# A change to a kernel

A Trainium2 kernel in Tile for eight cores. Each change is traced through the code before it is run; then its result is given, and at the end why.

## The inputs

From the reference program:

~~~python
D_MODEL = 1024
BATCH = 1
SEQ = 512
DEPTH = 1
PLE_DIM = 256
D_MIX = D_MODEL
CONV_CH = D_MIX // 2
CONV_GROUPS = 8
CONV_WIDTH = 31
ATTN_WIDTH = D_MIX - CONV_CH
HEAD_DIM = 64
N_HEADS = ATTN_WIDTH // HEAD_DIM
ROT_DIM = HEAD_DIM // 4
ROPE_THETA = 500000.0
MOBA_BLOCK = 256
MOBA_TOPK = 3
Q_CHUNK = 16
N_GROUPS = 4
EXPERTS_PER_GROUP = 8
N_EXPERTS = N_GROUPS * EXPERTS_PER_GROUP
TOPK_IN_GROUP = 2
D_EXPERT = D_MODEL // 4
IN_COLS = 2 * CONV_CH + 3 * ATTN_WIDTH
EPS = 1e-6
kernel_name = 'hymba_conformer_moba_hmoe_block'
_drawn_inputs = setup_float32
def setup_float32(seed: int = 0) -> dict:
    key = jax.random.key(0)
    ks = jax.random.split(key, 24)
    f32 = jnp.float32
    nrm = lambda k, shape, s: jax.random.normal(k, shape, f32) * s
    L = DEPTH
    return {
        'x': nrm(ks[0], (BATCH, SEQ, D_MODEL), 1.0),
        'p': nrm(ks[1], (DEPTH, BATCH, SEQ, PLE_DIM), 1.0),
        'g_mix': 1.0 + nrm(ks[2], (L, D_MODEL), 0.02),
        'w_in': nrm(ks[3], (L, D_MODEL, IN_COLS), D_MODEL ** -0.5),
        'w_dw': nrm(ks[4], (L, CONV_WIDTH, CONV_CH), CONV_WIDTH ** -0.5),
        'b_dw': nrm(ks[5], (L, CONV_CH), 0.02),
        'conv_ln_g': 1.0 + nrm(ks[6], (L, CONV_CH), 0.02),
        'conv_ln_b': nrm(ks[7], (L, CONV_CH), 0.02),
        'beta_conv': 1.0 + nrm(ks[8], (L, CONV_CH), 0.02),
        'beta_attn': 1.0 + nrm(ks[9], (L, ATTN_WIDTH), 0.02),
        'w_out': nrm(ks[10], (L, D_MIX, D_MODEL), D_MIX ** -0.5),
        'g_ffn': 1.0 + nrm(ks[11], (L, D_MODEL), 0.02),
        'w_group': nrm(ks[12], (L, D_MODEL, N_GROUPS), D_MODEL ** -0.5),
        'b_group': nrm(ks[13], (L, N_GROUPS), 0.01),
        'w_erouter': nrm(ks[14], (L, N_GROUPS, D_MODEL, EXPERTS_PER_GROUP), D_MODEL ** -0.5),
        'b_erouter': nrm(ks[15], (L, N_GROUPS, EXPERTS_PER_GROUP), 0.01),
        'w_gate': nrm(ks[16], (L, N_EXPERTS, D_MODEL, D_EXPERT), D_MODEL ** -0.5),
        'w_up': nrm(ks[17], (L, N_EXPERTS, D_MODEL, D_EXPERT), D_MODEL ** -0.5),
        'w_down': nrm(ks[18], (L, N_EXPERTS, D_EXPERT, D_MODEL), D_EXPERT ** -0.5),
        'g_ple': 1.0 + nrm(ks[19], (L, D_MODEL), 0.02),
        'w_ple_gate': nrm(ks[20], (L, D_MODEL, D_MODEL), D_MODEL ** -0.5),
        'b_ple_gate': nrm(ks[21], (L, D_MODEL), 0.02),
        'w_ple_proj': nrm(ks[22], (L, PLE_DIM, D_MODEL), PLE_DIM ** -0.5),
        'g_final': 1.0 + nrm(ks[23], (D_MODEL,), 0.02),
    }
def setup_float32(seed=0):
    import zlib
    import numpy as np
    out = dict(_drawn_inputs(seed))
    spreads = {}
    factors = {'conv_ln_g': 10.525,
     'conv_ln_b': 11.102,
     'beta_conv': 11.3,
     'beta_attn': 10.546,
     'b_group': 31.334,
     'b_erouter': 34.079,
     'g_ple': 64.0,
     'b_ple_gate': 64.0,
     'g_final': 8.495,
     'g_ffn': 4.983}
    for name, (base, spread) in spreads.items():
        noise = np.random.default_rng([zlib.crc32(name.encode()), seed]).standard_normal(out[name].shape)
        drawn = base * np.exp(spread * noise) if base else spread * noise
        out[name] = __import__('jax').numpy.asarray(drawn.astype(out[name].dtype))
    for name, factor in factors.items():
        out[name] = (out[name] * factor).astype(out[name].dtype)
    return out
def setup_inputs():
    return {k: jnp.asarray(v).astype(jnp.bfloat16) for k, v in setup_float32(0).items()}
~~~

## The kernel

This version passes the check below. Lines that stand in the diff are not repeated here, as marked.

~~~python
import numpy as np
import concourse.bass as bass
from concourse import mybir
F32 = mybir.dt.float32
BF = mybir.dt.bfloat16
H16 = mybir.dt.float16
ALU = mybir.AluOpType
AF = mybir.ActivationFunctionType
AX = mybir.AxisListType
CORES = ("core_a", "core_b", "hbm")
def input_shard_spec():
    return {
# ... lines 13 to 21 stand in the diff
    inv = np.power(np.float32(500000.0), -np.arange(0, 16, 2, dtype=np.float32) / 16)
    ang = pos[:, None] * inv[None, :]
    c, s = np.cos(ang).T, np.sin(ang).T
    C = np.ones((80, 512), np.float32)
    S = np.zeros((80, 512), np.float32)
    for b in (0, 64):
        C[b:b + 8] = c
        C[b + 8:b + 16] = c
        S[b:b + 8] = -s
        S[b + 8:b + 16] = s
    C[0:64] *= 0.125
    S[0:64] *= 0.125
    return np.stack([C, S], 1).astype(np.float16)
def kernel(tc, ins, outs):
    nc = tc.nc
    from contextlib import ExitStack
# ... lines 38 to 49 stand in the diff
        if name in TMP:
            return tm.tile(shape, dt, name=name, tag="t")
        if name in EARLY:
            if "ea" not in pools:
                pools["ea"] = tc.alloc_tile_pool(name="ea", bufs=1)
            return pools["ea"].tile(shape, dt, name=name, **k)
        if name in LATE:
            if "la" not in pools:
                pools["ea"].release()
                pools["la"] = tc.alloc_tile_pool(name="la", bufs=1, reuse_waits="tile")
            return pools["la"].tile(shape, dt, name=name, **k)
        return sb.tile(shape, dt, name=name, **k)
    def P(shape=(128, 512), dt=F32, name="bank"):
        return ps.tile(list(shape), dt, name=name, tag="bank")
    V, S, G, PE, SY = nc.vector, nc.scalar, nc.gpsimd, nc.tensor, nc.sync
# ... lines 65 to 82 stand in the diff
        SY.dma_start(out=xa[:, t, :], in_=xv[:, t, :])
    pcol = T([128, 5, 8], BF, "pcol")
    def pload(i, n):
        src = ins[n][0] if len(ins[n].shape) == 2 else ins[n][:]
        SY.dma_start(out=pcol[:, i, :], in_=src.rearrange("(p k) -> p k", k=8))
    pload(0, "g_mix")
    wi = T([128, 8, 5, 64], BF, "wi")
# ... lines 90 to 98 stand in the diff
    for i, n in enumerate(("conv_ln_g", "conv_ln_b", "beta_conv", "beta_attn")):
        SY.dma_start(out=ccol[:, i, :], in_=ins[n][0].rearrange("(p a) -> p a", a=4))
    xo = T([64, 1024], BF, "xo")
    SY.dma_start(out=xo[:], in_=x[bass.ds(pid * 64, 64), :])
    po = T([64, 256], BF, "po")
# ... lines 104 to 111 stand in the diff
    SY.dma_start(out=wrg[:], in_=ins["w_group"][0].rearrange("(p k) g -> p k g", k=8))
    for i, n in ((1, "g_ffn"), (2, "g_ple"), (3, "g_final"), (4, "b_ple_gate")):
        pload(i, n)
# ... lines 115 to 130 stand in the diff
                    pattern=[[-1, 128]], channel_multiplier=1)
    wz = T([128, 512], BF, "wz")
    V.memset(wz[:], 0.0)
    onesf = T([128, 128], F32, "onesf")
    V.memset(onesf[:], 1.0)
    onesb = T([128, 1], BF, "onesb")
    V.memset(onesb[:], 1.0)
    mhalf = T([128, 4], F32, "mhalf")
    V.memset(mhalf[:], -0.5)
    scr1 = T([128, 1], F32, "scr1")
    G.tensor_tensor(scr1[:], onesf[:, 0:1], mhalf[:, 0:1], op=ALU.pow)
    idb = T([128, 128], BF, "idb")
# ... lines 143 to 150 stand in the diff
    S.activation(scr2[:], mhalf[:, 0:1], AF.Exp)
    def warm(n, w=512):
# ... lines 153 to 280 stand in the diff
        return t.unsqueeze(1).to_broadcast([t.shape[0], n, 64])
    def stat(sq, n, dst_ps, ones):
        for r in range(n):
            PE.matmul(dst_ps, sq[:, r, :], ones, start=(r == 0), stop=(r == n - 1))
    def rpow(pp, n, eps, name):
        m = T([64, 1], F32, name + "m")
        V.tensor_scalar(m[:], pp, 1.0 / n, eps, op0=ALU.mult, op1=ALU.add)
        r = T([64, 1], F32, name + "r")
        G.tensor_tensor(r[:], m[:], mhalf[0:64, 0:1], op=ALU.pow)
        return r
    def bcast(r, K, name):
        d = T([64, 64], F32, name + "d")
        V.tensor_scalar(d[:], ident[0:64, 0:64], r[:], None, op0=ALU.mult)
        b = P([K, 64])
        PE.matmul(b[:], onesf[0:64, 0:K], d[:], start=True, stop=True)
        return b
    def ccolb(i):
        return ccol[:, i, :].unsqueeze(2).to_broadcast([128, 4, 64])
    mix = T([128, 8, 64], H16, "mix")
    onesh = T([128, 128], H16, "onesh")
    V.memset(onesh[:], 1.0 / 512)
    pmn = P([128, 64])
    for r in range(4):
# ... lines 304 to 309 stand in the diff
    stat(ysq, 4, pv_[:], onesb[:])
    lr = rpow(pv_[:], 512, 1e-6, "lr")
    lrb = bcast(lr, 128, "lr_")
    z = T([128, 4, 64], F32, "z")
    V.tensor_tensor(yc[:], yc[:], ccolb(0), op=ALU.mult)
    V.tensor_tensor(z[:], yc[:], bcn(lrb[:], 4), op=ALU.mult)
    V.tensor_tensor(z[:], z[:], ccolb(1), op=ALU.add)
    tz = T([128, 4, 64], F32, "tz")
    S.activation(tz[:], z[:], AF.Tanh, scale=0.5)
    cu = T([128, 4, 64], F32, "cu")
    V.scalar_tensor_tensor(cu[:], tz[:], 1.0, z[:], op0=ALU.add, op1=ALU.mult)
    csq = T([128, 4, 64], BF, "csq")
    S.activation(csq[:], cu[:], AF.Square, scale=0.5)
    V.scalar_tensor_tensor(cu[:], cu[:], 0.5, ccolb(2), op0=ALU.mult, op1=ALU.mult)
    pc = P([64, 1])
    stat(csq, 4, pc[:], onesb[:])
# ... lines 326 to 338 stand in the diff
            for r in range(4):
# ... lines 340 to 347 stand in the diff
    poT = T([128, 2, 64], BF, "poT")
    tp = P([128, 2, 64], BF)
    for k in range(2):
# ... lines 351 to 369 stand in the diff
    pxa = wout(1)
    rab = bcast(ra, 128, "ra_")
    rabs = T([128, 64], F32, "rabs")
    V.tensor_copy(rabs[:], rab[:])
# ... lines 374 to 396 stand in the diff
    V.tensor_reduce(gneg[:], lg[:, 0:4], axis=AX.X, op=ALU.max, negate=True)
    gex = T([64, 4], F32, "gex")
    gsum = T([64, 1], F32, "gsum")
    S.activation(gex[:], lg[:, 0:4], AF.Exp, bias=gneg[:], accum_out=gsum[:])
    gm = T([64, 4], F32, "gm")
    V.tensor_scalar(gm[:], lg[:, 0:4], gneg[:], 0.0, op0=ALU.add, op1=ALU.is_lt)
    em = T([64, 4, 8], F32, "em")
    V.scalar_tensor_tensor(em[:], gm[:].unsqueeze(2).to_broadcast([64, 4, 8]), -1e30,
                           lg[:, 4:36].rearrange("p (g e) -> p g e", g=4), op0=ALU.mult, op1=ALU.add)
    emf = em[:].rearrange("p g e -> p (g e)")
    top = T([64, 8], F32, "top")
    V.max(top[:], emf)
    nt = T([64, 1], F32, "nt")
    V.tensor_scalar(nt[:], top[:, 0:1], -1.0, None, op0=ALU.mult)
    ex = T([64, 32], F32, "ex")
    S.activation(ex[:], emf, AF.Exp, bias=nt[:])
    e2 = T([64, 1], F32, "e2")
    S.activation(e2[:], top[:, 1:2], AF.Exp, bias=nt[:])
    den = T([64, 1], F32, "den")
# ... lines 416 to 481 stand in the diff
    V.tensor_tensor(x3g[:], x3[:], colbc(2), op=ALU.mult)
    p3 = P([64, 1])
    stat(sq3, 8, p3[:], onesb[:])
    r3 = rpow(p3[:], 1024, 1e-6, "r3")
    r3b = bcast(r3, 128, "r3_")
    p_t = P([128, 8, 64])
    for d in range(8):
        for k in range(8):
            PE.matmul(p_t[:, d, :], wpg[:, k, :].rearrange("p (m k) -> p k m", k=8)[:, d, :], x3g[:, k, :], start=(k == 0), stop=(k == 7))
    lt = T([128, 8, 64], F32, "lt")
    r3s = T([128, 64], F32, "r3s")
    V.tensor_copy(r3s[:], r3b[:])
    V.tensor_tensor(lt[:], p_t[:], bcn(r3s[:], 8), op=ALU.mult)
    V.tensor_tensor(lt[:], lt[:], colbc(4), op=ALU.add)
    S.activation(lt[:], lt[:], AF.Tanh, scale=0.5)
    V.scalar_tensor_tensor(lt[:], lt[:], 1.0, pp[:], op0=ALU.add, op1=ALU.mult)
    x4 = T([128, 8, 64], F32, "x4")
    V.tensor_tensor(x4[:], x3[:], lt[:], op=ALU.add)
    sq4 = T([128, 8, 64], BF, "sq4")
    S.activation(sq4[:], x4[:], AF.Square)
    p4 = P([64, 1])
    stat(sq4, 8, p4[:], onesb[:])
    r4 = rpow(p4[:], 1024, 1e-6, "r4")
    x4g = T([128, 8, 64], F32, "x4g")
    V.tensor_tensor(x4g[:], x4[:], colbc(3), op=ALU.mult)
    fo = T([64, 1024], BF, "fo")
    fov = fo[:].rearrange("p (m k) -> p k m", k=8)
    for h in range(2):
        tp = P([64, 512])
        for k in range(4):
            PE.transpose(tp[:, k * 128:(k + 1) * 128], x4g[:, h * 4 + k, :], ident[:])
        if h:
# ... lines 514 to 534 stand in the diff
~~~

## The check

Each version is built for the chip and then run in the instruction-level simulator with its race detector on. The run must end, and the outputs must be finite and agree with the reference within bounds. A version can fail by a data race, a semaphore race, a deadlock, NaN or inf, wrong values, a read of memory that it has not written, or a refusal by the build. The simulator fills memory that was never written with NaN and refuses most reads of bytes that still belong to an earlier tile. Tile gives a tile its slot at its first write; tiles of one tag take their slots in the order in which the code first writes them, while other ready work may be reordered; a deadlock over slots is found when the kernel is built.

## Change 1, to the kernel above

~~~diff
--- before.py
+++ after.py
@@ -13,9 +13,6 @@
         "p": (None, None, CORES, None),
         "w_dw": (None, None, CORES),
         "b_dw": (None, CORES),
-        "w_gate": (None, CORES, None, None),
-        "w_up": (None, CORES, None, None),
-        "w_down": (None, CORES, None, None),
     }
 def _rope_tables():
     pos = np.arange(512, dtype=np.float32)
@@ -38,12 +35,12 @@
     with ExitStack() as es:
         sb = es.enter_context(tc.sbuf_pool(name="sb", bufs=1))
         ps = es.enter_context(tc.psum_pool(name="ps", bufs=8))
-        tm = es.enter_context(tc.sbuf_pool(name="tm", bufs=10))
+        tm = es.enter_context(tc.sbuf_pool(name="tm", bufs=8))
         with tc.manual_schedule():
             _body(tc, nc, ins, outs, sb, ps, tm)
 TMP = {"t1", "t2", "th", "yc", "ysq", "z", "tz", "cu", "csq", "asq", "sq2", "sq3", "lt", "sq4", "x4g", "x2g", "tg0", "tg1", "ug0", "ug1", "gb0", "gb1"}
-EARLY = {"xa", "wi", "w16", "wrot", "hT", "dg", "tab", "junk", "PT0", "PT1", "PT2", "PT3", "pr0", "pr1", "pr2", "pr3", "U2", "dr0", "dr1", "dr2", "dr3"}
-LATE = {"wpg", "hid", "ysd0", "ysd1", "x3", "x4", "fo", "x3g"}
+EARLY = {"xa", "wi", "qkr", "hT", "dg", "tab", "junk0", "junk1", "PT", "pr0", "pr1", "pr2", "pr3", "U2", "dr0", "dr1", "dr2", "dr3"}
+LATE = {"yb", "sT", "hg0", "hg1", "se0", "se1", "se2", "se3", "hd0", "hd1", "ysd0", "ysd1", "ysd2", "ysd3", "x3", "x4", "fo", "x3g"}
 def _body(tc, nc, ins, outs, sb, ps, tm):
     pools = {}
     def T(shape, dt, name, **k):
@@ -65,18 +62,21 @@
     out = outs[0]
     yr = T([128, 4, 64], H16, "yr")
     ar = T([128, 4, 64], H16, "ar")
-    hr = T([128, 8, 8, 64], BF, "hr")
-    gr = T([4, 8, 64], H16, "gr")
-    er = [T([128, 8, 4, 64], BF, f"er{i}") for i in range(2)]
+    hr = T([128, 4, 1024], BF, "hr")
+    ge = T([128, 4, 4], H16, "ge")
+    er = [T([128, 1024], BF, f"er{i}") for i in range(4)]
     fr = T([64, 8, 1024], BF, "fr")
-    shared = [t[:] for t in (yr, ar, hr, gr, er[0], er[1], fr)]
-    with tc.collective(replica_groups=[list(range(8))], shared_outs=shared, sems=7) as cc:
-        _main(tc, nc, ins, out, T, P, V, S, G, PE, SY, cc, yr, ar, hr, gr, er, fr)
+    shared = [t[:] for t in (yr, ar, hr, ge, *er, fr)]
+    with tc.collective(replica_groups=[list(range(8))], shared_outs=shared, sems=9) as cc:
+        _main(tc, nc, ins, out, T, P, V, S, G, PE, SY, cc, yr, ar, hr, ge, er, fr)
     pools["la"].release()
-def _main(tc, nc, ins, out, T, P, V, S, G, PE, SY, cc, yr, ar, hr, gr, er, fr):
+def _main(tc, nc, ins, out, T, P, V, S, G, PE, SY, cc, yr, ar, hr, ge, er, fr):
     sems = cc.sems
     pid = nc.sync.partition_id()
     x = ins["x"][0]
+    prB = T([32, 64], BF, "prB")
+    SY.dma_start(out=prB[0:31, :], in_=ins["w_dw"][0])
+    SY.dma_start(out=prB[31:32, :], in_=ins["b_dw"][:, :])
     xa = T([128, 4, 1024], BF, "xa")
     xv = x.rearrange("(t p) d -> p t d", p=128)
     for t in range(4):
@@ -90,9 +90,6 @@
     wv = ins["w_in"][0].rearrange("(p k) (c n) -> p k c n", k=8, c=5)
     for c in (0, 1, 2, 3, 4):
         SY.dma_start(out=wi[:, :, c, :], in_=wv[:, :, c, bass.ds(pid * 64, 64)])
-    prB = T([32, 64], BF, "prB")
-    SY.dma_start(out=prB[0:31, :], in_=ins["w_dw"][0])
-    SY.dma_start(out=prB[31:32, :], in_=ins["b_dw"][:, :])
     tab = T([80, 2, 512], H16, "tab")
     SY.dma_start(out=tab[:], in_=nc.inline_tensor(_rope_tables(), "rope")[:, :, :])
     ccol = T([128, 4, 4], BF, "ccol")
@@ -104,8 +101,7 @@
     SY.dma_start(out=po[:], in_=ins["p"][0, 0])
     wo = T([128, 8, 1024], BF, "wo")
     wov = ins["w_out"][0].rearrange("(h p a) d -> h p a d", h=2, a=4)
-    for h in range(2):
-        SY.dma_start(out=wo[:, 4 * h:4 * h + 4], in_=wov[h])
+    SY.dma_start(out=wo[:, 0:4], in_=wov[0])
     wr = T([128, 4, 8, 8], BF, "wr")
     SY.dma_start(out=wr[:], in_=ins["w_erouter"][0].rearrange("g (p k) e -> p g k e", k=8))
     wrg = T([128, 8, 4], BF, "wrg")
@@ -115,16 +111,19 @@
     brow = T([1, 36], BF, "brow")
     SY.dma_start(out=brow[:, 0:4], in_=ins["b_group"][:, :])
     SY.dma_start(out=brow[:, 4:36], in_=ins["b_erouter"][:, :, :].rearrange("o g e -> o (g e)"))
-    wpp = T([128, 2, 1024], BF, "wpp")
-    SY.dma_start(out=wpp[:], in_=ins["w_ple_proj"][0].rearrange("(k p) n -> p k n", p=128))
     wg = T([128, 4, 8, 256], BF, "wg")
     wu = T([128, 4, 8, 256], BF, "wu")
     wd = T([128, 4, 2, 1024], BF, "wd")
-    def load_e(dst, n, es, k):
+    wpg = T([128, 8, 1024], BF, "wpg")
+    wpp = T([128, 2, 1024], BF, "wpp")
+    def load_e(dst, n, es):
+        k = dst.shape[2]
         for e in es:
-            SY.dma_start(out=dst[:, e], in_=ins[n][0, e].rearrange("(p k) n -> p k n", k=k) if k == 8 else
-                         ins[n][0, e].rearrange("(k p) n -> p k n", p=128))
-    load_e(wg, "w_gate", range(4), 8)
+            w = ins[n][0, bass.ds(pid + 8 * e, 1)]
+            SY.dma_start(out=dst[:, e], in_=w.rearrange("o (p k) n -> p (o k) n", k=k))
+    def hold(dst):
+        V.memset(dst, 0.0)
+    SY.dma_start(out=wo[:, 4:8], in_=wov[1])
     ident = T([128, 128], F32, "ident")
     G.memset(ident[:], 0.0)
     G.affine_select(out=ident[:], in_=ident[:], compare_op=ALU.not_equal, fill=1.0, base=0,
@@ -143,8 +142,15 @@
     V.tensor_copy(idb[:], ident[:])
     idh = T([128, 128], H16, "idh")
     V.tensor_copy(idh[:], ident[:])
-    wrot = T([128, 8, 128], H16, "wrot")
-    V.memset(wrot[:], 0.0)
+    perm = T([128, 80], H16, "perm")
+    V.memset(perm[:], 0.0)
+    for b in (0, 64):
+        V.tensor_copy(perm[:, b:b + 8], idh[:, b + 8:b + 16])
+        V.tensor_copy(perm[:, b + 8:b + 16], idh[:, b:b + 8])
+    cmask = T([128, 128], BF, "cmask")
+    G.memset(cmask[:], 0.0)
+    G.affine_select(out=cmask[:], in_=cmask[:], compare_op=ALU.is_ge, fill=-1e30, base=0,
+                    pattern=[[-1, 128]], channel_multiplier=1)
     U2 = T([128, 286], H16, "U2")
     V.memset(U2[0:64, 0:30], 0.0)
     scr2 = T([128, 1], F32, "scr2")
@@ -153,128 +159,159 @@
         b = P()
         for _ in range(n):
             PE.matmul(b[:, 0:w], wz[:, 0:128], wz[:, 0:w], start=True, stop=True)
-    warm(9)
+    warm(5)
+    wdw = T([128, 32], F32, "wdw")
+    pB_ps = P([64, 32], BF)
+    PE.transpose(pB_ps[:], prB[:], idb[0:32, 0:32])
+    V.tensor_copy(wdw[0:64], pB_ps[:])
+    S.copy(wdw[64:128], pB_ps[:])
+    warm(6)
+    dg = T([128, 31, 128], H16, "dg")
+    def diag(j, eng):
+        eng.tensor_scalar(dg[:, j, :], (ident if eng is G else idh)[:], wdw[:, j:j + 1], 0.5, op0=ALU.mult, op1=ALU.mult)
+    for j in range(0, 4):
+        diag(j, G)
+    for j in range(16, 22):
+        diag(j, V)
     hT = T([128, 8, 512], H16, "hT")
     junk = [T([128, 1024], BF, f"junk{i}") for i in range(2)]
-    ssq = T([128, 4], F32, "ssq")
+    ssq = T([128, 8], F32, "ssq")
     rstd = T([128, 4], F32, "rstd")
-    w16 = T([128, 8, 320], H16, "w16")
     wif = wi[:].rearrange("p k c n -> p k (c n)")
     def norm_stat(t):
-        if t % 2 == 0:
+        if t < 3:
             S.activation(junk[0][:], xa[:, t, :], AF.Square, scale=1.0 / 32, accum_out=ssq[:, t:t + 1])
         else:
-            V.scalar_tensor_tensor(junk[1][:], xa[:, t, :], 1.0 / 1024, xa[:, t, :], op0=ALU.mult, op1=ALU.mult, accum_out=ssq[:, t:t + 1])
+            S.activation(junk[0][:, 0:512], xa[:, t, 0:512], AF.Square, scale=1.0 / 32, accum_out=ssq[:, t:t + 1])
+            V.scalar_tensor_tensor(junk[1][:, 0:512], xa[:, t, 512:1024], 1.0 / 1024, xa[:, t, 512:1024], op0=ALU.mult, op1=ALU.mult, accum_out=ssq[:, 4:5])
     def norm_r(t):
-        V.tensor_scalar(ssq[:, t:t + 1], ssq[:, t:t + 1], 1e-6, None, op0=ALU.add)
+        V.tensor_scalar(ssq[:, t:t + 1], ssq[:, t:t + 1], 1e-6 if t < 3 else ssq[:, 4:5], None if t < 3 else 1e-6, op0=ALU.add,
+                        **({} if t < 3 else dict(op1=ALU.add)))
         G.tensor_tensor(rstd[:, t:t + 1], ssq[:, t:t + 1], mhalf[:, 0:1], op=ALU.pow)
-    def norm_t(t):
         dr = T([128, 128], H16, f"dr{t}")
         V.tensor_scalar(dr[:], idh[:], rstd[:, t:t + 1], None, op0=ALU.mult)
+        return dr
+    def norm_t(t, dr):
         xk = xa[:, t, :].rearrange("p (m k) -> p k m", k=8)
+        cs = slice(t * 128, (t + 1) * 128)
         for h in range(2):
             tp = P([128, 4, 128])
             for k in range(4):
                 PE.matmul(tp[:, k, :], xk[:, h * 4 + k, :], dr[:], start=True, stop=True)
-            if h:
-                V.tensor_copy(hT[:, 4:8, t * 128:(t + 1) * 128], tp[:])
+            if h == 0 or t < 2:
+                V.tensor_tensor(hT[:, 4 * h:4 * h + 4, cs], tp[:], pcol[:, 0, 4 * h:4 * h + 4].unsqueeze(2).to_broadcast([128, 4, 128]), op=ALU.mult)
             else:
-                S.copy(hT[:, 0:4, t * 128:(t + 1) * 128], tp[:])
-    def wscale(c0, c1):
-        V.tensor_tensor(w16[:, :, c0:c1], wif[:, :, c0:c1], pcol[:, 0, :].unsqueeze(2).to_broadcast([128, 8, c1 - c0]), op=ALU.mult)
+                for k in range(4):
+                    S.activation(hT[:, 4 * h + k, cs], tp[:, k, :], AF.Copy, scale=gmf[:, 4 * h + k:4 * h + k + 1])
+    gmf = T([128, 8], F32, "gmf")
+    V.tensor_copy(gmf[:], pcol[:, 0, :])
     norm_stat(0)
     norm_stat(1)
-    norm_r(0)
+    dr0 = norm_r(0)
     norm_stat(2)
-    norm_r(1)
-    norm_t(0)
+    norm_t(0, dr0)
     norm_stat(3)
-    norm_r(2)
-    norm_t(1)
-    norm_r(3)
-    norm_t(2)
-    wscale(0, 128)
-    norm_t(3)
-    wscale(128, 256)
-    for b in (0, 64):
-        G.tensor_copy(wrot[:, :, b:b + 8], w16[:, :, 128 + b + 8:128 + b + 16])
-        G.tensor_copy(wrot[:, :, b + 8:b + 16], w16[:, :, 128 + b:128 + b + 8])
-    wdw = T([128, 32], F32, "wdw")
-    pB_ps = P([64, 32], BF)
-    PE.transpose(pB_ps[:], prB[:], idb[0:32, 0:32])
-    S.copy(wdw[0:64], pB_ps[:])
-    S.copy(wdw[64:128], pB_ps[:])
-    dg = T([128, 31, 128], H16, "dg")
-    def proj(w):
+    dr1 = norm_r(1)
+    norm_t(1, dr1)
+    for j in range(4, 6):
+        diag(j, G)
+    dr2 = norm_r(2)
+    dr3 = norm_r(3)
+    norm_t(2, dr2)
+    norm_t(3, dr3)
+    for j in range(6, 16):
+        diag(j, G)
+    for j in range(22, 31):
+        diag(j, V)
+    def proj(c0, c1):
         o = P()
         for k in range(8):
-            PE.matmul(o[:], w(k), hT[:, k, :], start=(k == 0), stop=(k == 7))
+            PE.matmul(o[:], wif[:, k, c0:c1], hT[:, k, :], start=(k == 0), stop=(k == 7))
         return o
-    p_ag = proj(lambda k: w16[:, k, 0:128])
+    p_ag = proj(0, 128)
     th = T([64, 512], F32, "th")
     S.activation(th[:], p_ag[64:128], AF.Tanh, scale=0.5)
-    for j in range(31):
-        if j % 2 == 0:
-            V.tensor_scalar(dg[:, j, :], idh[:], wdw[:, j:j + 1], 0.5, op0=ALU.mult, op1=ALU.mult)
-        else:
-            G.tensor_scalar(dg[:, j, :], ident[:], wdw[:, j:j + 1], 0.5, op0=ALU.mult, op1=ALU.mult)
-    wscale(256, 320)
-    p_qk = proj(lambda k: w16[:, k, 128:256])
-    p_rt = proj(lambda k: wrot[:, k, :])
+    p_qk = proj(128, 256)
     V.scalar_tensor_tensor(U2[0:64, 30:286], th[:, 0:256], 1.0, p_ag[0:64, 0:256], op0=ALU.add, op1=ALU.mult)
     V.scalar_tensor_tensor(U2[64:128, 0:286], th[:, 226:512], 1.0, p_ag[0:64, 226:512], op0=ALU.add, op1=ALU.mult)
+    qkr = T([128, 512], H16, "qkr")
+    S.copy(qkr[:], p_qk[:])
     qT = T([64, 512], H16, "qT")
     kT = T([64, 512], H16, "kT")
     t1 = T([80, 512], F32, "t1")
     t2 = T([80, 512], F32, "t2")
-    S.copy(kT[:], p_qk[64:128])
-    V.tensor_tensor(t1[:], p_qk[0:80], tab[:, 0, :], op=ALU.mult)
-    V.tensor_tensor(t2[:], p_rt[0:80], tab[:, 1, :], op=ALU.mult)
+    p_v = P([128, 4, 64])
+    for t in range(4):
+        for k in range(8):
+            PE.matmul(p_v[:, t, :], hT[:, k, t * 128:(t + 1) * 128], wif[:, k, 256:320], start=(k == 0), stop=(k == 7))
+    vt = T([128, 4, 64], H16, "vt")
+    S.copy(vt[:], p_v[:])
+    S.copy(kT[:], qkr[64:128])
+    V.tensor_tensor(t1[:], qkr[0:80], tab[:, 0, :], op=ALU.mult)
+    p_y = P([128, 256])
+    p_rt = P([80, 512])
+    for j in range(31):
+        PE.matmul(p_y[:], dg[:, j, :], U2[:, j:j + 256], start=(j == 0), stop=(j == 30))
+        if j == 7:
+            PE.matmul(p_rt[:], perm[:], qkr[:], start=True, stop=True)
+    V.tensor_tensor(t2[:], p_rt[:], tab[:, 1, :], op=ALU.mult)
     V.tensor_tensor(kT[0:16], t1[64:80], t2[64:80], op=ALU.add)
     V.tensor_tensor(qT[:], t1[0:64], t2[0:64], op=ALU.add)
-    p_y = P([128, 256])
-    for j in range(31):
-        PE.matmul(p_y[:], dg[:, j, :], U2[:, j:j + 256], start=(j == 0), stop=(j == 30))
     ys = T([64, 512], H16, "ys")
     S.activation(ys[:, 0:256], p_y[0:64], AF.Identity, bias=wdw[0:64, 31:32])
     S.activation(ys[:, 256:512], p_y[64:128], AF.Identity, bias=wdw[64:128, 31:32])
     cc.remote_dma_broadcast_einops(yr[:], ys[:].rearrange_multi_partition("(b a) t -> b a t", a=4), remote_sem=sems[0], rearrange="R b a (S f) -> S (R b) a f")
-    p_v = P([128, 4, 64])
-    for t in range(4):
-        for k in range(8):
-            PE.matmul(p_v[:, t, :], hT[:, k, t * 128:(t + 1) * 128], w16[:, k, 256:320], start=(k == 0), stop=(k == 7))
-    vt = T([128, 4, 64], H16, "vt")
-    S.copy(vt[:], p_v[:])
-    cmask = T([128, 128], BF, "cmask")
-    G.memset(cmask[:], 0.0)
-    G.affine_select(out=cmask[:], in_=cmask[:], compare_op=ALU.is_ge, fill=-1e30, base=0,
-                    pattern=[[-1, 128]], channel_multiplier=1)
-    PT = [T([128, 512 - 128 * j], H16, f"PT{j}") for j in range(4)]
+    PT = T([128, 4, 512], H16, "PT")
     rs = T([128, 4], F32, "rs")
     nm = T([128, 4], F32, "nm")
-    sps = []
+    sps, prs, dns = {}, {}, {}
     for i in (3, 2, 1, 0):
         W = (i + 1) * 128
         s = P()
         PE.matmul(s[:, 0:W], qT[:, i * 128:W], kT[:, 0:W], start=True, stop=False)
         PE.matmul(s[:, i * 128:W], idb[:], cmask[:], start=False, stop=True)
-        sps.append(s)
-    prs = []
-    for s, i in zip(sps, (3, 2, 1, 0)):
+        sps[i] = s
+    def a_max(i):
         W = (i + 1) * 128
-        V.tensor_reduce(nm[:, i:i + 1], s[:, 0:W], axis=AX.X, op=ALU.max, negate=True)
-        pr = T([128, W], H16, f"pr{i}")
-        S.activation(pr[:], s[:, 0:W], AF.Exp, bias=nm[:, i:i + 1], accum_out=rs[:, i:i + 1])
-        prs.append(pr)
-        if i < 3:
-            att_norm(i + 1, prs[-2], rs, V, P, PE, S, PT, idh, T)
-    att_norm(0, prs[-1], rs, V, P, PE, S, PT, idh, T)
+        V.tensor_reduce(nm[:, i:i + 1], sps[i][:, 0:W], axis=AX.X, op=ALU.max, negate=True)
+    def a_exp(i):
+        W = (i + 1) * 128
+        prs[i] = T([128, W], H16, f"pr{i}")
+        S.activation(prs[i][:], sps[i][:, 0:W], AF.Exp, bias=nm[:, i:i + 1], accum_out=rs[:, i:i + 1])
+    def a_rec(i):
+        V.reciprocal(rs[:, i:i + 1], rs[:, i:i + 1])
+        dns[i] = T([128, 128], H16, f"dr{i}")
+        V.tensor_scalar(dns[i][:], idh[:], rs[:, i:i + 1], None, op0=ALU.mult)
+    def a_tr(i, act):
+        tp = P([128, 4, 128])
+        for j in range(i + 1):
+            PE.matmul(tp[:, j, :], prs[i][:, j * 128:(j + 1) * 128], dns[i][:], start=True, stop=True)
+        dst = PT[:, 0:i + 1, i * 128:(i + 1) * 128]
+        if act:
+            S.copy(dst, tp[:, 0:i + 1, :])
+        else:
+            V.tensor_copy(dst, tp[:, 0:i + 1, :])
+    a_max(3)
+    a_max(2)
+    a_exp(3)
+    a_max(1)
+    a_rec(3)
+    a_exp(2)
+    a_max(0)
+    a_tr(3, False)
+    a_exp(1)
+    a_rec(2)
+    a_exp(0)
+    a_tr(2, True)
+    a_rec(1)
+    a_rec(0)
+    a_tr(1, False)
+    a_tr(0, True)
     p_o = P([64, 512])
     for j in range(4):
-        PE.matmul(p_o[:, j * 128:512], vt[:, j, :], PT[j][:], start=(j == 0), stop=(j == 3))
+        PE.matmul(p_o[:, j * 128:512], vt[:, j, :], PT[:, j, j * 128:512], start=(j == 0), stop=(j == 3))
     at = T([64, 512], H16, "at")
-    V.tensor_copy(at[:, 0:256], p_o[:, 0:256])
-    S.copy(at[:, 256:512], p_o[:, 256:512])
+    S.copy(at[:], p_o[:])
     cc.remote_dma_broadcast_einops(ar[:], at[:].rearrange_multi_partition("(b a) t -> b a t", a=4), remote_sem=sems[1], rearrange="R b a (S f) -> S (R b) a f")
     cc.wait_inc(sems[0], 16, acquire=[yr[:]])
     def bcn(t, n):
@@ -304,6 +341,8 @@
         PE.matmul(pmn[:], onesh[:], yr[:, r, :], start=(r == 0), stop=(r == 3))
     yc = T([128, 4, 64], F32, "yc")
     V.tensor_tensor(yc[:], yr[:], bcn(pmn[:], 4), op=ALU.subtract)
+    hold(wg[0:1, 0, 0, 0:1])
+    load_e(wg, "w_gate", range(4))
     ysq = T([128, 4, 64], BF, "ysq")
     S.activation(ysq[:], yc[:], AF.Square)
     pv_ = P([64, 1])
@@ -326,13 +365,21 @@
     rc = rpow(pc[:], 512, 1e-6, "rc")
     rcb = bcast(rc, 128, "rc_")
     V.tensor_tensor(mix[:, 0:4], cu[:], bcn(rcb[:], 4), op=ALU.mult)
+    iota = T([128, 128], F32, "iota")
+    G.iota(iota[:], pattern=[[1, 128]], base=1, channel_multiplier=0, allow_small_or_imprecise_dtypes=True)
+    ltri = T([128, 128], BF, "ltri")
+    G.memset(ltri[:], 1.0)
+    G.affine_select(out=ltri[:], in_=ltri[:], compare_op=ALU.is_gt, fill=0.0, base=0,
+                    pattern=[[1, 128]], channel_multiplier=-1)
+    bsel = T([128, 16], BF, "bsel")
+    V.tensor_reduce(bsel[:], ident[:].rearrange("p (r b) -> p b r", r=8), axis=AX.X, op=ALU.max)
     xoT = T([128, 8, 64], F32, "xoT")
     xok = xo[:].rearrange("p (m k) -> p k m", k=8)
     tp = P([128, 8, 64], BF)
     for k in range(8):
         PE.transpose(tp[:, k, :], xok[:, k, :], idb[0:64, 0:64])
     S.copy(xoT[:], tp[:])
-    woh = wo[:].bitcast(H16)
+    woh = wo[:]
     def wout(h):
         p_x = P([128, 8, 64])
         for d in range(8):
@@ -340,8 +387,6 @@
                 w = woh[:, 4 * h + r, :].rearrange("p (m k) -> p k m", k=8)[:, d, :]
                 PE.matmul(p_x[:, d, :], w, mix[:, 4 * h + r, :], start=(r == 0), stop=(r == 3))
         return p_x
-    for r in range(8):
-        V.tensor_copy(woh[:, r, :], wo[:, r, :])
     pxc = wout(0)
     xc = T([128, 8, 64], F32, "xc")
     V.tensor_tensor(xc[:], pxc[:], xoT[:], op=ALU.add)
@@ -351,19 +396,21 @@
         PE.transpose(tp[:, k, :], po[:, k * 128:(k + 1) * 128], idb[0:64, 0:64])
     S.copy(poT[:], tp[:])
     wrf = T([128, 8, 36], F32, "wrf")
-    G.tensor_copy(wrf[:, :, 0:4], wrg[:])
-    G.tensor_copy(wrf[:, :, 4:36].rearrange("p k (g e) -> p k g e", g=4), wr[:].rearrange("p g k e -> p k g e"))
+    G.tensor_tensor(wrf[:, :, 0:4], wrg[:], pcol[:, 1, :].unsqueeze(2).to_broadcast([128, 8, 4]), op=ALU.mult)
+    for g in range(4):
+        G.tensor_tensor(wrf[:, :, 4 + 8 * g:12 + 8 * g], wr[:, g], pcol[:, 1, :].unsqueeze(2).to_broadcast([128, 8, 8]), op=ALU.mult)
     bf_ = T([1, 36], F32, "bf_")
     V.tensor_copy(bf_[:], brow[:])
     p_b = P([64, 36])
     PE.matmul(p_b[:], onesf[0:1, 0:64], bf_[:], start=True, stop=True)
     bb = T([64, 36], F32, "bb")
     S.copy(bb[:], p_b[:])
-    load_e(wu, "w_up", range(4), 8)
     cc.wait_inc(sems[1], 16, acquire=[ar[:]])
     asq = T([128, 4, 64], BF, "asq")
     S.activation(asq[:], ar[:], AF.Square)
     V.tensor_tensor(mix[:, 4:8], ar[:], ccolb(3), op=ALU.mult)
+    hold(wu[0:1, 0, 0, 0:1])
+    load_e(wu, "w_up", range(4))
     pa = P([64, 1])
     stat(asq, 4, pa[:], onesb[:])
     ra = rpow(pa[:], 512, 1e-6, "ra")
@@ -374,23 +421,24 @@
     x2 = T([128, 8, 64], F32, "x2")
     V.tensor_tensor(x2[:], pxa[:], bcn(rabs[:], 8), op=ALU.mult)
     V.tensor_tensor(x2[:], x2[:], xc[:], op=ALU.add)
-    load_e(wd, "w_down", range(4), 2)
     def colbc(i):
         return pcol[:, i, :].unsqueeze(2).to_broadcast([128, 8, 64])
     sq2 = T([128, 8, 64], BF, "sq2")
     S.activation(sq2[:], x2[:], AF.Square)
-    x2g = T([128, 8, 64], F32, "x2g")
+    x2g = T([128, 8, 64], BF, "x2g")
     V.tensor_tensor(x2g[:], x2[:], colbc(1), op=ALU.mult)
+    p_l = P([64, 36])
+    for k in range(8):
+        PE.matmul(p_l[:], x2[:, k, :], wrf[:, k, :], start=(k == 0), stop=(k == 7))
     p2 = P([64, 1])
     stat(sq2, 8, p2[:], onesb[:])
     r2 = rpow(p2[:], 1024, 1e-6, "r2")
-    p_l = P([64, 36])
+    tp2 = P([64, 8, 128], BF)
     for k in range(8):
-        PE.matmul(p_l[:], x2g[:, k, :], wrf[:, k, :], start=(k == 0), stop=(k == 7))
-    r2b = bcast(r2, 128, "r2_")
-    h2 = T([128, 8, 64], BF, "h2")
-    V.tensor_tensor(h2[:], x2g[:], bcn(r2b[:], 8), op=ALU.mult)
-    cc.remote_dma_broadcast_einops(hr[:], h2[:], remote_sem=sems[2], repeat="R p k f -> S p R k f")
+        PE.transpose(tp2[:, k, :], x2g[:, k, :], idb[:])
+    h2 = T([64, 8, 128], BF, "h2")
+    S.activation(h2[:], tp2[:], AF.Copy, scale=r2[:])
+    cc.remote_dma_broadcast_einops(hr[:], h2[:].rearrange("p k f -> p (k f)").rearrange_multi_partition("(b a) f -> b a f", a=4), remote_sem=sems[2], repeat="R b a f -> S (R b) a f")
     lg = T([64, 36], F32, "lg")
     V.scalar_tensor_tensor(lg[:], p_l[:], r2[:], bb[:], op0=ALU.mult, op1=ALU.add)
     gneg = T([64, 1], F32, "gneg")
@@ -416,66 +464,130 @@
     V.scalar_tensor_tensor(den[:], e2[:], 1.0, gsum[:], op0=ALU.add, op1=ALU.mult)
     V.reciprocal(den[:], den[:])
     V.scalar_tensor_tensor(ex[:], emf, top[:, 1:2], ex[:], op0=ALU.is_ge, op1=ALU.mult)
-    gt = T([64, 32], H16, "gt")
-    V.tensor_scalar(gt[:], ex[:], den[:], None, op0=ALU.mult)
-    sel = T([4, 4, 128], H16, "sel")
-    V.memset(sel[:], 0.5)
-    G.affine_select(out=sel[:], in_=sel[:], compare_op=ALU.is_equal, fill=0.0, base=0,
-                    pattern=[[-1, 4], [0, 128]], channel_multiplier=1)
-    p_gT = P([32, 64], H16)
-    PE.transpose(p_gT[:], gt[:], idh[0:64, 0:64])
-    gT = T([32, 64], H16, "gT")
-    V.tensor_copy(gT[:], p_gT[:])
-    cc.remote_dma_broadcast_einops(gr[:], gT[:], remote_sem=sems[3], rearrange="R (S e) f -> S e R f")
+    gt = T([64, 8, 4], H16, "gt")
+    V.tensor_scalar(gt[:].rearrange("p s g -> p g s"), ex[:].rearrange("p (g s) -> p g s", g=4), den[:], None, op0=ALU.mult)
+    cc.remote_dma_broadcast_einops(ge[:], gt[:].rearrange("p s g -> p (s g)").rearrange_multi_partition("(b a) f -> b a f", a=4), remote_sem=sems[3], rearrange="R b a (S g) -> S (R b) a g")
+    cc.wait_inc(sems[3], 16, acquire=[ge[:]])
+    mk = T([128, 4, 4], BF, "mk")
+    V.tensor_scalar(mk[:], ge[:], 0.0, None, op0=ALU.is_gt)
+    hold(wd[0:1, 0, 0, 0:1])
+    load_e(wd, "w_down", range(4))
+    SY.dma_start(out=wpg[:], in_=ins["w_ple_gate"][0].rearrange("(p k) n -> p k n", k=8))
+    SY.dma_start(out=wpp[:], in_=ins["w_ple_proj"][0].rearrange("(k p) n -> p k n", p=128))
+    pcnt = P([1, 4])
+    for a in range(4):
+        PE.matmul(pcnt[:], onesb[:], mk[:, a, :], start=(a == 0), stop=(a == 3))
+    ppos = P([128, 4, 4])
+    for a in range(4):
+        PE.matmul(ppos[:], ltri[:], mk[:, a, :].unsqueeze(1).to_broadcast([128, 4, 4]), start=(a == 0), stop=False)
+    for a in range(3):
+        PE.matmul(ppos[:, a + 1:4, :], idb[:], mk[:, a, :].unsqueeze(1).to_broadcast([128, 3 - a, 4]), start=False, stop=(a == 2))
+    pos = T([128, 4, 4], F32, "pos")
+    V.scalar_tensor_tensor(pos[:], ppos[:], 1.0, mk[:], op0=ALU.add, op1=ALU.mult)
+    cnt = T([1, 4], mybir.dt.int32, "cnt")
+    V.tensor_scalar(cnt[:], pcnt[:], 1.0, 128.0, op0=ALU.max, op1=ALU.min)
+    for e in range(4):
+        n = PE.value_load(cnt[0:1, e:e + 1], min_val=1, max_val=128)
+        PE.move_shape([PE.shape_register(e)], [[(1, n)]])
     cc.wait_inc(sems[2], 16, acquire=[hr[:]])
-    cc.wait_inc(sems[3], 16, acquire=[gr[:]])
-    wpg = T([128, 8, 1024], BF, "wpg")
-    SY.dma_start(out=wpg[:], in_=ins["w_ple_gate"][0].rearrange("(p k) n -> p k n", k=8))
-    hid = T([128, 4, 2, 512], BF, "hid")
-    for e in range(4):
-        p_g = P()
-        PE.matmul(p_g[:], sel[:, e, :], gr[:].rearrange("p a b -> p (a b)"), start=True, stop=True)
-        gb = T([128, 512], F32, f"gb{e % 2}")
-        S.copy(gb[:], p_g[:])
-        for m in range(2):
-            pg, pu = P(), P()
+    yb = T([128, 4, 1024], BF, "yb")
+    sT = T([128, 4, 4, 128], BF, "sT")
+    hg = [T([128, 8, 128], BF, f"hg{i}") for i in range(2)]
+    st = {}
+    def mk_sel(e):
+        se = T([128, 4, 128], BF, f"se{e}")
+        for a in range(4):
+            V.tensor_scalar(se[:, a, :], iota[:], pos[:, a, e:e + 1], None, op0=ALU.is_equal)
+        st["s", e] = se
+    def gather(e):
+        se = st["s", e]
+        sr = PE.shape_register(e)
+        for h in range(2):
+            b = P([128, 4, 128])
+            for k in range(4):
+                for a in range(4):
+                    kk = 4 * h + k
+                    PE.matmul(b[:, k, :].shape_from_register(sr), hr[:, a, kk * 128:(kk + 1) * 128], se[:, a, :].shape_from_register(sr), start=(a == 0), stop=(a == 3))
+            if h:
+                V.tensor_copy(hg[e % 2][:, 4:8], b[:])
+            else:
+                S.copy(hg[e % 2][:, 0:4], b[:])
+        b = P([128, 4, 128], BF)
+        for a in range(4):
+            PE.transpose(b[:, a, :], se[:, a, :], idb[:])
+        S.copy(sT[:, e], b[:])
+        b = P([128, 1])
+        for a in range(4):
+            PE.matmul(b[:], se[:, a, :], geb[:, a, e:e + 1], start=(a == 0), stop=(a == 3))
+        gs = T([128, 1], F32, f"gs{e}")
+        V.tensor_scalar(gs[:], b[:], 0.5, None, op0=ALU.mult)
+        st["g", e] = gs
+    def expert(e):
+        sr = PE.shape_register(e)
+        b = P([128, 4, 128])
+        PE.matmul(b[:].rearrange("p a b -> p (a b)"), wz[:, 0:128], wz[:], start=True, stop=True)
+        for m in range(4):
+            w = wg if m < 2 else wu
             for k in range(8):
-                PE.matmul(pg[:], wg[:, e, k, m * 128:(m + 1) * 128], hr[:, :, k, :], start=(k == 0), stop=(k == 7))
-            for k in range(8):
-                PE.matmul(pu[:], wu[:, e, k, m * 128:(m + 1) * 128], hr[:, :, k, :], start=(k == 0), stop=(k == 7))
-            tg = T([128, 512], F32, f"tg{m}")
-            S.activation(tg[:], pg[:], AF.Tanh, scale=0.5)
-            V.scalar_tensor_tensor(tg[:], tg[:], 1.0, pg[:], op0=ALU.add, op1=ALU.mult)
-            ug = T([128, 512], F32, f"ug{m}")
-            V.tensor_tensor(ug[:], pu[:], gb[:], op=ALU.mult)
-            G.tensor_tensor(hid[:, e, m, :], tg[:], ug[:], op=ALU.mult)
-    for half in range(2):
-        ysd = T([128, 4, 512], BF, f"ysd{half}")
-        for d4 in range(4):
-            d = half * 4 + d4
-            pd = P()
+                PE.matmul(b[:, m, :].shape_from_register(sr), w[:, e, k, (m % 2) * 128:(m % 2 + 1) * 128], hg[e % 2][:, k, :].shape_from_register(sr), start=False, stop=(k == 7))
+        t = T([128, 2, 128], F32, f"tg{e % 2}")
+        S.activation(t[:], b[:, 0:2], AF.Tanh, scale=0.5)
+        V.scalar_tensor_tensor(t[:], t[:], 1.0, b[:, 0:2], op0=ALU.add, op1=ALU.mult)
+        hd = T([128, 2, 128], BF, f"hd{e % 2}")
+        V.tensor_tensor(hd[:], t[:], b[:, 2:4], op=ALU.mult)
+        st["h", e] = hd
+    def down(e):
+        hd = st["h", e]
+        for h in range(2):
+            b = P()
+            for m in range(2):
+                PE.matmul(b[:], hd[:, m, :], wd[:, e, m, h * 512:(h + 1) * 512], start=(m == 0), stop=(m == 1))
+            if h:
+                S.activation(yb[:, e, 512:1024], b[:], AF.Copy, scale=st["g", e][:])
+            else:
+                V.tensor_scalar(yb[:, e, 0:512], b[:], st["g", e][:], None, op0=ALU.mult)
+    mk_sel(0)
+    geb = T([128, 4, 4], BF, "geb")
+    V.tensor_copy(geb[:], ge[:])
+    gather(0)
+    mk_sel(1)
+    gather(1)
+    expert(0)
+    mk_sel(2)
+    gather(2)
+    expert(1)
+    down(0)
+    mk_sel(3)
+    gather(3)
+    expert(2)
+    down(1)
+    expert(3)
+    down(2)
+    down(3)
+    ysds = [T([128, 1024], BF, f"ysd{a}") for a in range(4)]
+    for a in range(4):
+        for h in range(2):
+            b = P()
             for e in range(4):
-                for m in range(2):
-                    PE.matmul(pd[:], wd[:, e, m, :].rearrange("p (m k) -> p k m", k=8)[:, d, :], hid[:, e, m, :], start=(e + m == 0), stop=(e == 3 and m == 1))
-            if d4 % 2:
-                V.tensor_copy(ysd[:, d4, :], pd[:])
+                PE.matmul(b[:], sT[:, e, a, :], yb[:, e, h * 512:(h + 1) * 512], start=(e == 0), stop=(e == 3))
+            if h:
+                S.copy(ysds[a][:, 512:1024], b[:])
             else:
-                S.copy(ysd[:, d4, :], pd[:])
-        cc.remote_dma_broadcast_einops(er[half][:], ysd[:], remote_sem=sems[4 + half], rearrange="R p k (S f) -> S p R k f")
-    for half in range(2):
-        cc.wait_inc(sems[4 + half], 16, acquire=[er[half][:]])
-    x3 = T([128, 8, 64], F32, "x3")
-    for half in range(2):
-        pm = P([128, 4, 64])
-        for r in range(8):
-            PE.matmul(pm[:], idb[:], er[half][:, r], start=(r == 0), stop=(r == 7))
-        V.tensor_tensor(x3[:, half * 4:half * 4 + 4], pm[:], x2[:, half * 4:half * 4 + 4], op=ALU.add)
+                V.tensor_copy(ysds[a][:, 0:512], b[:])
+        cc.remote_dma_broadcast_einops(er[a][:], ysds[a][:].rearrange_multi_partition("(S b) f -> S b f", S=8), remote_sem=sems[4 + a], rearrange="R S b f -> S (R b) f")
     p_pp = P([128, 8, 64])
     for d in range(8):
         for k in range(2):
             PE.matmul(p_pp[:, d, :], wpp[:, k, :].rearrange("p (m k) -> p k m", k=8)[:, d, :], poT[:, k, :], start=(k == 0), stop=(k == 1))
     pp = T([128, 8, 64], F32, "pp")
     S.activation(pp[:], p_pp[:], AF.Copy, scale=0.5)
+    x3 = T([128, 8, 64], F32, "x3")
+    pm = P([128, 8, 16, 4])
+    for a in range(4):
+        cc.wait_inc(sems[4 + a], 16, acquire=[er[a][:]])
+        for k in range(8):
+            PE.matmul(pm[:, k, :, a], er[a][:].rearrange("p (m k) -> p k m", k=8)[:, k, :], bsel[:], start=True, stop=True)
+    V.tensor_tensor(x3[:], pm[:].rearrange("p k b a -> p k (b a)"), x2[:], op=ALU.add)
     sq3 = T([128, 8, 64], BF, "sq3")
     S.activation(sq3[:], x3[:], AF.Square)
     x3g = T([128, 8, 64], BF, "x3g")
@@ -514,21 +626,8 @@
             V.tensor_scalar(fov[:, 4:8, :], tp[:].rearrange("p (k m) -> p k m", k=4), r4[:], None, op0=ALU.mult)
         else:
             S.activation(fov[:, 0:4, :], tp[:].rearrange("p (k m) -> p k m", k=4), AF.Copy, scale=r4[:])
-    cc.remote_dma_broadcast_einops(fr[:], fo[:], remote_sem=sems[6], repeat="R p f -> S p R f")
-    cc.wait_inc(sems[6], 16, acquire=[fr[:]])
+    cc.remote_dma_broadcast_einops(fr[:], fo[:], remote_sem=sems[8], repeat="R p f -> S p R f")
+    cc.wait_inc(sems[8], 16, acquire=[fr[:]])
     ov = out[0].rearrange("(r p) d -> p r d", p=64)
     SY.dma_start(out=ov[:, 0:4, :], in_=fr[:, 0:4, :])
     S.dma_start(out=ov[:, 4:8, :], in_=fr[:, 4:8, :])
-def att_norm(i, pr, rs, V, P, PE, S, PT, idh, T):
-    V.reciprocal(rs[:, i:i + 1], rs[:, i:i + 1])
-    dn = T([128, 128], H16, f"dr{i}")
-    V.tensor_scalar(dn[:], idh[:], rs[:, i:i + 1], None, op0=ALU.mult)
-    tp = P([128, 4, 128])
-    for j in range(i + 1):
-        PE.matmul(tp[:, j, :], pr[:, j * 128:(j + 1) * 128], dn[:], start=True, stop=True)
-    for j in range(i + 1):
-        dst = PT[j][:, (i - j) * 128:(i - j + 1) * 128]
-        if j % 2:
-            V.tensor_copy(dst, tp[:, j, :])
-        else:
-            S.copy(dst, tp[:, j, :])
~~~

### Trace

1. Hunks in order.
 - Shard spec: three expert weights become unsharded.
 - Pools: `tm` goes from 10 to 8 slots, and EARLY/LATE names change.
 - Shared tiles: `hr` and `er` change shape, `er` goes from two tiles to four, and `ge` takes the place of `gr`; semaphores go from 7 to 9.
 - Loads: `prB` moves first, `wo` is split, `load_e` is rewritten to pick expert `pid + 8 * e`, and `hold` is added.
 - Constants: `perm`, and `cmask` moved.
 - Norm: `g_mix` moves from `w16` into `hT`.
 - Projection, rope through `perm`, and the conv and attention order.
 - Router: `wrf` carries `g_ffn`, and `h2` is transposed to token rows.
 - MoE: rank, selection matrix, gather with a shape register, expert, down, scatter.
 - Reduction through `bsel`; the last broadcast uses `sems[8]`.

2. Shards and expert index. With `w = ins[n][0, bass.ds(pid + 8 * e, 1)]`, core 3 loads experts 3, 11, 19 and 27, which is local expert 3 of groups 0 to 3. The gate tile is `gt[64, 8, 4]`, filled as `"p (g s) -> p g s"` and sent with `S` equal to s. Core 3 therefore receives column 8g+3 for every g. The indices agree.

3. Space. Bytes per partition, padded to 32.
 - sb: shared 33824; loads 89504 (`wo`, `wpg`, `wg`, `wu` and `wd` are 16384 each, `wpp` 4096); constants 3104; front half 4896; mixer and router 12256; norm helpers 1408; gates, `pp` and small tiles about 3328. The sum is 148320.
 - tm: 8 x 2048 = 16384.
 - ea: 8192 + 5120 + 1024 + 8192 + 7936 + 2048 + 4096 + 4096 + 2560 + 576 + 1024 = 44864.
 - The total is 209568. The Trainium skill's SBUF page gives about 208 KiB usable, 212992. `la` sums to 36864 and takes the place of `ea`. It fits by about 3.4 KB.

4. Slots of tag "t". The first writes run `th, t1, t2, yc, ysq, z, tz, cu, csq, asq, sq2, x2g, tg0...`. The ninth, `csq`, needs `th`'s slot, and `th` is last read by the `U2` lines long before. No holder waits on a later one.

5. EARLY after release. The first LATE name is `yb`, after the acquire of `hr`. The last EARLY reads are `PT` in `p_o`, and all `dr`, `pr` and `qkr` reads come earlier. `dr0` is reused by `a_rec(0)` after `norm_t(0, dr0)` has read it. This closes.

6. Rope. Columns 0:8 of `perm` are rows 8:16 of the identity, columns 8:16 are rows 0:8, and the same holds at 64. `p_rt` thus swaps the halves that `w16`/`wrot` used to swap. `p_rt` is issued inside the `p_y` group at j=7, but it is another tile and so another bank, so its start leaves `p_y`'s bits alone. Mixed BF and H16 operands occur already in `xk` against `dr`, with the same two dtypes on the same engine.

7. Norm. `ssq[:, 4:5]` is written by the vector half of `norm_stat(3)` and read as a scalar by `norm_r(3)`, which follows. The scale `gmf` is [128,1] per k, and `pcol[:, 0]` is loaded before. `hT` carries `g_mix` with the partition as p and k as column, matching `"(p k)"` of `wi`.

8. Router. `wrf` times `pcol[:, 1]` against plain `x2` equals the old product, and `lg` multiplies by `r2`. `tp2` is 8 x 128 x 2 = 2048 bytes, one bank. `h2[tok, k, p]` sent as `(R b) a f` puts token 64R+4b+a at partition 16R+b, index a.

9. Ranks. `ltri[q, p]` is 1 for p-q > 0, so the four matmuls count chosen tokens on lower partitions over all a. The second loop adds earlier a of the same partition: a=0 to columns 1:4, a=1 to 2:4, a=2 to 3:4. `pos` is then 1..count, and `iota` starts at base=1, so slot j matches rank j+1. The mean count is 512 x 2 / 32 = 32, against a cap of 128.

10. Gather. The matmuls write `b[:, k, :].shape_from_register(sr)`, only n columns, and then `V.tensor_copy(hg[e % 2][:, 4:8], b[:])` reads all 128. Does the tail count as stale? With n near 32, about 96 columns per k are untouched by this tile. The PSUM page states that first_mm clears bits and not data, so those bytes hold a previous tenant's values. Their values reach nothing: `expert` reads `hg[e % 2][:, k, :].shape_from_register(sr)`, the same n columns. Whether the register-shaped write is credited to the whole static extent is not printed. This stays a possible refused read, not a certain one.

11. Expert bank. `PE.matmul(b[:].rearrange("p a b -> p (a b)"), wz[:, 0:128], wz[:], start=True...)` zeroes all 512 columns and sets their bits, and the 32 later matmuls use start=False. The tail is 0, so `hd`'s tail is 0. For m=0 and m=1 the weight is `wg[:, e, k, (m % 2) * 128:(m % 2 + 1) * 128]`. Hidden unit m*128+p therefore lands on partition p of `b[:, m]`, and likewise for `wu` at m=2 and 3. `hd[p, m, slot]` holds hidden unit 128m+p.

12. Down weights. Does `wd` hold row 128m+p at [p, m]? The new loader takes `k = dst.shape[2]`, which is 2 for `wd` ([128, 4, 2, 1024]), and loads with `"o (p k) n -> p (o k) n"`. So `wd[p, e, m, :]` holds row 2p+m. The removed line used `"(k p) n -> p k n"` for that case, row 128m+p.
 - First trip: p=0, m=0 is row 0 in both.
 - p=1, m=0: `hd` has unit 1, `wd` has row 2.
 - Middle: p=64, m=0: unit 64 against row 128.
 - p=0, m=1: unit 128 against row 1.
 - Last: p=127, m=1: unit 255 against row 255.
 Only units 0 and 255 meet their own row. `down` does `PE.matmul(b[:], hd[:, m, :], wd[:, e, m, h * 512:(h + 1) * 512]...)`, so 254 of 256 hidden units multiply the wrong row. No line permutes the columns of `wg` or `wu` to make up for it; both are read in contiguous 128s.

13. Size of the error. `g_ffn` is about 5, so gate and up values are about 5 and the expert output is comparable in size to `x2`. The sum enters `x3` and then the PLE gate and final norm. The values stay finite but differ grossly.

14. Scatter and reduction. `sT` is the transpose of `se`, one bank in BF of 1024 bytes. `er[a]` has partition 16R+b, and `bsel[p, b]` is 1 where p mod 16 is b, so it sums over R. The `"p k b a -> p k (b a)"` order is the token order. `sems[4 + a]` runs 4 to 7, and `sems[8]` is the ninth of 9. `hold(wd[0:1, 0, 0, 0:1])` orders the first expert's load after the memset, and `wd` has no earlier reader.

15. Tiles `hd0` and `hg[0]`. `down(0)` precedes `expert(2)`, `gather(2)` follows `expert(0)`, and `down(1)` precedes `expert(3)`. No slot cycle forms.

16. Weighing. The row mismatch of `w_down` in step 12 is certain on every schedule. The tail read in step 10 would come earlier, but it rests on bookkeeping not printed. The forecast is a run that ends, finite, with wrong MoE sums.

Verdict before the run: it gives wrong values (chance of passing: 3 in 100).

### Result

The version read memory that it had not written, or went out of bounds.

~~~text
concourse.bass_interp.WorkerFailure: Worker process crashed during simulation: 1 (exit code 1), 2 (exit code 1), 3 (exit code 1), 4 (exit code 1), 5 (exit code 1), 6 (exit code 1), 7 (exit code 1), 8 (exit code 1)
Worker 1 raised RuntimeError: Attempt to read data for psum tensor bank_846 (id: 43) accessed memory that's potentially conflicting with
- bank_306 (line 60, id: 11)
- bank_449 (line 60, id: 19)
~~~

## Trying a fix

Step 10 suspected this. Counting `P()` calls makes id 43, `bank_846`, `gather(0)`'s first bank. Ids 11 (`norm_t(3)`) and 19 (`sps[1]`, 256 columns), eight slots apart, still own its tail. The whole bank must be written first. Step 12's `w_down` rows are mended too.

~~~diff
--- before.py
+++ after.py
@@ -121,5 +121,5 @@
         for e in es:
             w = ins[n][0, bass.ds(pid + 8 * e, 1)]
-            SY.dma_start(out=dst[:, e], in_=w.rearrange("o (p k) n -> p (o k) n", k=k))
+            SY.dma_start(out=dst[:, e], in_=w.rearrange("o (p k) n -> p (o k) n" if k == 8 else "o (k p) n -> p (o k) n", k=k))
     def hold(dst):
         V.memset(dst, 0.0)
@@ -505,8 +505,9 @@
         for h in range(2):
             b = P([128, 4, 128])
+            PE.matmul(b[:].rearrange("p a b -> p (a b)"), wz[:, 0:128], wz[:], start=True, stop=True)
             for k in range(4):
                 for a in range(4):
                     kk = 4 * h + k
-                    PE.matmul(b[:, k, :].shape_from_register(sr), hr[:, a, kk * 128:(kk + 1) * 128], se[:, a, :].shape_from_register(sr), start=(a == 0), stop=(a == 3))
+                    PE.matmul(b[:, k, :].shape_from_register(sr), hr[:, a, kk * 128:(kk + 1) * 128], se[:, a, :].shape_from_register(sr), start=False, stop=(a == 3))
             if h:
                 V.tensor_copy(hg[e % 2][:, 4:8], b[:])
~~~

The zero matmul writes all 512 columns and sets their bits, so register-shaped matmuls with start=False add onto zero and both copies read only this tile's bytes, as `expert` already does. No tile or byte is added. The `w_down` loader now gives row 128m+p, matching `hd`. The remaining risk is a fault after the gather that the first one hid: a race in the register-shaped accesses, or values beyond the bounds. Chance of passing: 77 in 100.

The patched version stopped with an error in the simulator.

~~~text
concourse.bass_interp.WorkerFailure: Worker process crashed during simulation: 2 (exit code 1), 3 (exit code 1), 4 (exit code 1), 5 (exit code 1), 6 (exit code 1), 7 (exit code 1), 8 (exit code 1)
Worker 2 raised RuntimeError: I-848: start=False matmul into bank_846 outside an open accumulation group in that PSUM bank (none started, already stopped, or the data belongs to another group): missing start=True?
(The other workers' errors are in this exception's `raised`, and on stderr.)
~~~

### A second try, on top of the first

The first fault is gone and the patch fell short: the read of `bank_846` no longer shows, but I-848, a start=False matmul into it, now stops the run. The added zero matmul carries stop=True, so it closes its accumulation group before the first gather matmul, whose start=False needs an open one. The gather would close it again at a == 3 of every k. The change's `expert` has the same slip: its zero matmul closes the group, and stop=(k == 7) falls four times in one bank. The repair must keep one group open from the zero write to the last matmul of the bank, at k == 3, a == 3 in `gather` and m == 3, k == 7 in `expert`. `ppos` and the masked scores already stop once, on a part of their bank.

~~~diff
--- before.py
+++ after.py
@@ -505,9 +505,9 @@
         for h in range(2):
             b = P([128, 4, 128])
-            PE.matmul(b[:].rearrange("p a b -> p (a b)"), wz[:, 0:128], wz[:], start=True, stop=True)
+            PE.matmul(b[:].rearrange("p a b -> p (a b)"), wz[:, 0:128], wz[:], start=True, stop=False)
             for k in range(4):
                 for a in range(4):
                     kk = 4 * h + k
-                    PE.matmul(b[:, k, :].shape_from_register(sr), hr[:, a, kk * 128:(kk + 1) * 128], se[:, a, :].shape_from_register(sr), start=False, stop=(a == 3))
+                    PE.matmul(b[:, k, :].shape_from_register(sr), hr[:, a, kk * 128:(kk + 1) * 128], se[:, a, :].shape_from_register(sr), start=False, stop=(k == 3 and a == 3))
             if h:
                 V.tensor_copy(hg[e % 2][:, 4:8], b[:])
@@ -527,9 +527,9 @@
         sr = PE.shape_register(e)
         b = P([128, 4, 128])
-        PE.matmul(b[:].rearrange("p a b -> p (a b)"), wz[:, 0:128], wz[:], start=True, stop=True)
+        PE.matmul(b[:].rearrange("p a b -> p (a b)"), wz[:, 0:128], wz[:], start=True, stop=False)
         for m in range(4):
             w = wg if m < 2 else wu
             for k in range(8):
-                PE.matmul(b[:, m, :].shape_from_register(sr), w[:, e, k, (m % 2) * 128:(m % 2 + 1) * 128], hg[e % 2][:, k, :].shape_from_register(sr), start=False, stop=(k == 7))
+                PE.matmul(b[:, m, :].shape_from_register(sr), w[:, e, k, (m % 2) * 128:(m % 2 + 1) * 128], hg[e % 2][:, k, :].shape_from_register(sr), start=False, stop=(m == 3 and k == 7))
         t = T([128, 2, 128], F32, f"tg{e % 2}")
         S.activation(t[:], b[:, 0:2], AF.Tanh, scale=0.5)
~~~

Each bank now has one group: opened over 512 zeros, added to within the register-shaped columns, closed once before any copy or activation reads it. Sums are unchanged and no space is added. The risk is that the closing matmul covers only n columns, though the score tiles are closed by a part and read whole; beyond that, the scatter, reduction and value bounds have not yet been reached by a run. Chance of passing: 77 in 100.

The patched version passed the check.

The run confirms the zero write with one group per bank; it was not run on a chip. The `w_down` hunk was not tested alone. The zero writes in `gather` remove the refused reads at the price of eight extra 512-column matmuls. On a chip they and the moved stops change no value that is used; only the `w_down` hunk does.

"The whole bank must be written first" is too strong: cutting both copies to n columns would also keep them off the tail. "The repair must keep one group open" is too: in `gather`, start=(a == 0) opens its own. "As `expert` already does" cited a refused pattern. "The first fault is gone" was not yet shown: the second run stopped at a matmul before the copy that had been refused, and only the last run reached that copy.

## Why change 1 failed

The deciding rule is the check's: most reads of bytes that still belong to an earlier tile are refused, and these copies' reads were. Before the change, each expert matmul wrote a whole 512-column bank, so no tail was left for a copy to read.

The second fault has its own rule, shown by the second run: as the message puts it, start=False matmuls like these need a group still open in their bank. On a chip, the PSUM page says that `last_mm` has no observable effect, so the early stop would do no harm there. Nor would the tail read: old data stays readable, and `expert` takes only n columns of `hg`.

The trace in hindsight. Step 10 found the place and let it go: "This stays a possible refused read, not a certain one." It supposed that the matmul might be credited with the full static extent. Counting `P()` calls would have shown before the run that the slot had older tenants. That the values "reach nothing" is true and answers the chip, not the check.

Step 11 described the expert bank's start=False matmuls without asking whether the stop=True of the zero matmul had closed their group. The first try copied that pattern and was refused.

Step 16 said that the tail read comes earlier, yet ranked the later `w_down` fault first. Its forecast of a run that ends with finite outputs was false.

Step 12 holds: `wd` has row 2p+m where `hd` has unit 128m+p. The patched version no longer has that mismatch. No run shows it alone, since both failing runs stopped before `down`; the wrong values forecast from it were never observed.

To carry over. When a matmul's output is cut to a register-held length, check that every reader of that PSUM tile is cut to the same length or that the rest was written first. Harmless tail values do not satisfy a check that refuses bytes of an earlier tile. Where a zero matmul supplies the rest and start=False matmuls follow, keep its group open until the last of them.
